# A change to a kernel

A Trainium2 kernel in raw Bass. Each change is traced through the code before it is run; then its result is given, and at the end why.

## The inputs

From the reference program:

~~~python
D_MODEL = 1024
BATCH = 1
SEQ = 256
DEPTH = 1
DN_HEADS = 8
DN_HEAD_DIM = 128
DN_WIDTH = DN_HEADS * DN_HEAD_DIM
DN_CONV = 4
DN_CHUNK = 64
MOBA_HEADS = 8
MOBA_HEAD_DIM = 128
MOBA_WIDTH = MOBA_HEADS * MOBA_HEAD_DIM
MOBA_BLOCK = 256
MOBA_TOPK = 3
MOBA_QCHUNK = 16
REL_BUCKETS = 32
REL_MAX_DIST = 2048
N_BRANCH = 2
SPLITS = (3 * DN_WIDTH, DN_WIDTH, DN_HEADS, DN_HEADS, 3 * MOBA_WIDTH, MOBA_WIDTH, N_BRANCH * D_MODEL)
D_IN_PROJ = sum(SPLITS)
NORM_EPS = 1e-6
NEG_INF = -1e30
kernel_name = 'hybrid_deltanet_moba_block'
_drawn_inputs = setup_inputs
def setup_inputs(seed: int = 0) -> dict:
    key = jax.random.key(seed)
    ks = jax.random.split(key, 12)
    f32 = jnp.float32
    x = jax.random.normal(ks[0], (BATCH, SEQ, D_MODEL), f32)
    norm_pre_w = 1.0 + 0.1 * jax.random.normal(ks[1], (D_MODEL,), f32)
    w_in = jax.random.normal(ks[2], (D_MODEL, D_IN_PROJ), f32) * D_MODEL ** -0.5
    b_gate = 0.1 * jax.random.normal(ks[3], (N_BRANCH * D_MODEL,), f32)
    conv_w = jax.random.normal(ks[4], (DN_CONV, 3 * DN_WIDTH), f32) * DN_CONV ** -0.5
    dn_a_log = jnp.log(jax.random.uniform(ks[5], (DN_HEADS,), f32, minval=1.0, maxval=16.0))
    dt = jnp.exp(jax.random.uniform(ks[6], (DN_HEADS,), f32, minval=math.log(1e-3), maxval=math.log(1e-1)))
    dn_dt_bias = dt + jnp.log(-jnp.expm1(-dt))
    dn_onorm_w = 1.0 + 0.1 * jax.random.normal(ks[7], (DN_HEAD_DIM,), f32)
    rel_bias = 0.5 * jax.random.normal(ks[8], (REL_BUCKETS, MOBA_HEADS), f32)
    w_branch = jax.random.normal(ks[9], (N_BRANCH, DN_WIDTH, D_MODEL), f32) * DN_WIDTH ** -0.5
    w_out = jax.random.normal(ks[10], (D_MODEL, D_MODEL), f32) * D_MODEL ** -0.5
    norm_post_w = 1.0 + 0.1 * jax.random.normal(ks[11], (D_MODEL,), f32)
    return {'x': x, 'norm_pre_w': norm_pre_w, 'w_in': w_in, 'b_gate': b_gate, 'conv_w': conv_w,
            'dn_a_log': dn_a_log, 'dn_dt_bias': dn_dt_bias, 'dn_onorm_w': dn_onorm_w,
            'rel_bias': rel_bias, 'w_branch': w_branch, 'w_out': w_out, 'norm_post_w': norm_post_w}
def setup_inputs(seed=0):
    import zlib
    import numpy as np
    out = dict(_drawn_inputs(seed))
    spreads = {}
    factors = {}
    for name, (base, spread) in spreads.items():
        noise = np.random.default_rng([zlib.crc32(name.encode()), seed]).standard_normal(out[name].shape)
        drawn = base * np.exp(spread * noise) if base else spread * noise
        out[name] = __import__('jax').numpy.asarray(drawn.astype(out[name].dtype))
    for name, factor in factors.items():
        out[name] = (out[name] * factor).astype(out[name].dtype)
    return out
~~~

## The kernel

This version passes the check below. Parts that the changes do not touch are left out, as marked.

~~~python
from contextlib import ExitStack
import numpy as np
import concourse.bass as bass
from concourse import mybir
F32 = mybir.dt.float32
F32R = mybir.dt.float32r
ALU = mybir.AluOpType
ACT = mybir.ActivationFunctionType
AX_X = mybir.AxisListType.X
P = 128
HALF = P // 2
D = 1024
SEQ = 256
NC = SEQ // P
KT = D // P
HEADS = 8
EPS = 1e-6
NEG_INF = -1e30
BUCKETS, MAX_DIST = 32, 2048
SCALE = float(P) ** -0.5
CONV = 4
BLK = 32
NBLK = P // BLK
SLOTS = 4
LEAD = 2
WARM = 7
FIRST = "KVKKVKKVKKVKVVVV"
K_TILES = [n for n, kind in enumerate(FIRST) if kind == "K"]
V_TILES = [n for n, kind in enumerate(FIRST) if kind == "V"]
EARLY = 12
GATES_A = len(FIRST)
HEAD0 = GATES_A + EARLY
PER_HEAD = 6
GATES_B = HEAD0 + HEADS * PER_HEAD
BRANCH0 = GATES_B + 2 * KT - EARLY
OUT0 = BRANCH0 + 2 * KT
TILES = OUT0 + KT
A0, A_STRIDE = 3 * HEAD0, 3 * PER_HEAD
U0, W0, UW_STRIDE = 99, 114, 18
TOKENS = {10: 0, 16: 1, 19: 2, 24: 3, 27: 4, 32: 5, 35: 6, 41: 7}
SIM = {28: 0, 29: 1, 30: 2, 31: 3, 36: 4, 37: 5, 42: 6, 43: 7}
E0 = 26
GATE_ROWS = [(60, 61), (72, 73), (88, 91), (3 * BRANCH0, 3 * BRANCH0 + 1)]
GATE_TANH = [62, 74, 94, 3 * BRANCH0 + 3]
M_TURN = 3 * BRANCH0 + 40
PAIRS = BLK // 2
STEPS = 18
SUB_AT = [56, 57, 57, 59, 60, 62, 63, 65, 66, 68, 71, 71, 72, 74, 75, 77, 79, 80]
COL_Q, COL_K, COL_V, COL_ZA = 0, D, 2 * D, 3 * D
COL_BD = 4 * D
COL_B = COL_BD + 2 * HEADS
HEAD_COLS = [COL_Q, COL_V, COL_B + D, COL_B, COL_ZA, COL_B + 3 * D]
COL_VB = COL_B + 2 * D
COL_GATE = COL_B + 4 * D
R_PRE, R_ON, ROWS = CONV * 24, CONV * 24 + 8, CONV * 24 + 9
C_ID, C_ONE, C_TRI, C_ALL = (P * i for i in range(4))
BIAS_W = 384
# ... lines 58 to 73 left out
def build(nc, x, norm_pre_w, w_in, b_gate, conv_w, dn_a_log, dn_dt_bias, dn_onorm_w, rel_bias, w_branch, w_out,
          norm_post_w, consts, onehot, out):
    with ExitStack() as ctx:
        def sb(name, shape, dt=F32):
            return ctx.enter_context(nc.sbuf_tensor(name, shape, dt))
        def sem(name):
            return ctx.enter_context(nc.semaphore(name))
        banks = ctx.enter_context(nc.psum_tensor("banks", [P, 8 * 512], F32))
        bank = [banks[:, 512 * i:512 * i + 512] for i in range(8)]
# ... lines 83 to 85 left out
        m_banks = [(bA, bB), (bank[0], bank[1])]
        raw = sb("raw", [P, SLOTS, D])
        w_hi = sb("w_hi", [P, SLOTS, D], F32R)
        w_lo = sb("w_lo", [P, SLOTS, D], F32R)
        xin = sb("xin", [P, NC, D])
        xn = res = xin
        cst = sb("cst", [P, C_ALL])
        relb = sb("relb", [BUCKETS + 1, HEADS])
# ... lines 94 to 102 left out
        bias = sb("bias", [P, HEADS, SEQ])
        tiny = sb("tiny", [P, 32])
        bd = sb("bd", [P, NC, 2 * HEADS])
        gt = sb("gt", [P, 12, NC, HEADS])
# ... lines 107 to 143 left out
        def two(start):
            return sub[:, start:start + 256].rearrange("p (c n) -> p c n", c=NC)
        u2, xl, oo, on = [two(0), two(256)], two(512), two(768), two(1024)
        v0, v0d, s1, r1, qs, v1 = (sub[:, 1280 + P * i:1280 + P * i + P] for i in range(6))
        def token_major(a):
            return a.rearrange("p k n -> p (k n)").rearrange("p (c n) -> p c n", c=NC)
# ... lines 150 to 164 left out
        bias_rows = nc.dram_tensor("bias_rows", [HEADS, BIAS_W], F32, kind="Internal").ap()
        g_rows = nc.dram_tensor("g_rows", [HEADS, SEQ], F32, kind="Internal").ap()
        m_blocks = nc.dram_tensor("m_blocks", [HEADS * NC, NBLK, BLK, BLK], F32, kind="Internal").ap()
        t_blocks = nc.dram_tensor("t_blocks", [HEADS * NC, NBLK, BLK, BLK], F32, kind="Internal").ap()
# ... lines 169 to 172 left out
        def tap(k, w, h):
            col = 24 * k + 8 * w + h
            return vec[:, col:col + 1]
        def one(a):
            return a.rearrange("p (a n) -> p a n", a=1)
        def chunks(a):
            return a.rearrange("p (c n) -> p c n", c=NC)
        def lo_done(n):
            return 2 if isinstance(n, int) and n == 0 else n + 3
        s_A = sem("s_A")
        s_A_p = sem("s_A_p")
# ... lines 184 to 225 left out
        s_gv = sem("s_gv")
        s_gz = sem("s_gz")
        s_hT = sem("s_hT")
        s_h_hi = sem("s_h_hi")
        s_h_lo = sem("s_h_lo")
        s_hi = sem("s_hi")
        s_vn = sem("s_vn")
        s_hot = sem("s_hot")
        s_ident = sem("s_ident")
        s_k0 = sem("s_k0")
        s_kact = sem("s_kact")
        s_ks_p = sem("s_ks_p")
        s_ksq = sem("s_ksq")
        s_kt_p = sem("s_kt_p")
        s_la = sem("s_la")
        s_lo = sem("s_lo")
        s_m_a = sem("s_m_a")
        s_m_b = sem("s_m_b")
        s_m_sum = sem("s_m_sum")
        s_m_turned = sem("s_m_turned")
        s_m_hi = sem("s_m_hi")
        s_m_lo = sem("s_m_lo")
        s_mdiag = sem("s_mdiag")
        s_lac = sem("s_lac")
        s_mx = sem("s_mx")
        s_nk = sem("s_nk")
        s_nmx = sem("s_nmx")
        s_o0_p = sem("s_o0_p")
        s_o1_p = sem("s_o1_p")
        s_o_f = sem("s_o_f")
        s_o_p = sem("s_o_p")
        s_o_r = sem("s_o_r")
        s_o_sq = sem("s_o_sq")
        s_o_t = sem("s_o_t")
        s_o_w = sem("s_o_w")
        s_on = sem("s_on")
        s_oo = sem("s_oo")
        s_ot_p = sem("s_ot_p")
        s_out = sem("s_out")
        s_pexp = sem("s_pexp")
        s_pn = sem("s_pn")
        s_post = sem("s_post")
        s_power = sem("s_power")
        s_pre_c = sem("s_pre_c")
        s_pre_r = sem("s_pre_r")
        s_pre_sq = [sem(f"s_pre_sq{c}") for c in range(NC)]
        s_pre_x = [sem(f"s_pre_x{c}") for c in range(NC)]
        s_pre_x0b = sem("s_pre_x0b")
        s_pre_x1a = sem("s_pre_x1a")
        s_pt = sem("s_pt")
        s_pt_p = sem("s_pt_p")
        s_pv_p = sem("s_pv_p")
        s_q_p = sem("s_q_p")
        s_qs = sem("s_qs")
        s_qs_p = sem("s_qs_p")
        s_qsq = sem("s_qsq")
        s_r1 = sem("s_r1")
        s_raw = [sem(f"s_raw{i}") for i in range(SLOTS)]
        s_relb = sem("s_relb")
        s_rnq = sem("s_rnq")
        s_rows = sem("s_rows")
# ... lines 287 to 328 left out
        def _(sp):
            for c in range(NC):
                sp.dma_start(xin[:, c, :], x[0, c * P:(c + 1) * P, :]).then_inc(s_x_in[c], 16)
            sp.dma_start(cst[:, 0:P], consts[:, 0:P]).then_inc(s_ident, 16)
            sp.dma_start(rows[0:R_PRE, :], conv_w.rearrange("k (t p) -> (k t) p", p=P)).then_inc(s_rows, 16)
            sp.dma_start(rows[R_PRE:R_ON, :], norm_pre_w.rearrange("(t p) -> t p", p=P)).then_inc(s_rows, 16)
            sp.dma_start(rows[R_ON:ROWS, :], dn_onorm_w.rearrange("(t p) -> t p", p=P)).then_inc(s_rows, 16)
            def load(n, t, src):
                if t % 2 == 0 and not (isinstance(n, int) and n < SLOTS):
                    sp.wait_ge(s_lo, n)
                slot = t % SLOTS
                sp.dma_start(raw[:, slot, :].rearrange("p (k n) -> p k n", k=src.shape[1]), src).then_inc(s_raw[slot], 16)
            def w_tile(col):
                return w_in[:, col:col + P].rearrange("(k p) n -> p k n", p=P)
            def first_load(n):
                kind, i = FIRST[n], FIRST[:n].count(FIRST[n])
                if kind == "K":
                    load(n, n, w_tile(COL_K + P * i))
                else:
                    col = COL_VB + 512 * (i // 4)
                    load(n, n, w_in[256 * (i % 4):256 * (i % 4) + 256, col:col + 512].rearrange("(k p) n -> p k n", p=P))
            def group_load(n, src):
                load(n, n, src.rearrange("(k p) n -> p k n", p=P))
            def gate_load(n, group, q):
                col = COL_GATE + 512 * group
                group_load(n, w_in[256 * q:256 * q + 256, col:col + 512])
            first_load(0)
            sp.dma_start(hot, onehot).then_inc(s_hot, 16)
            sp.dma_start(relb[0:BUCKETS, :], rel_bias).then_inc(s_hot, 16)
            first_load(1)
            sp.dma_start(cst[:, P:], consts[:, P:]).then_inc(s_cst, 16)
            sp.dma_start(wbd[:], w_in[:, COL_BD:COL_B].rearrange("(k p) n -> p k n", p=P)).then_inc(s_bd_w, 16)
            sp.dma_start(alog[:], dn_a_log.rearrange("(a n) -> a n", a=1).to_broadcast([P, HEADS])).then_inc(s_small, 16)
            sp.dma_start(dtb[:], dn_dt_bias.rearrange("(a n) -> a n", a=1).to_broadcast([P, HEADS])).then_inc(s_small, 16)
            for n in range(2, len(FIRST)):
                first_load(n)
                if n == 12:
                    sp.wait_ge(s_bd_p, 1)
                    for group in range(3):
                        part = b_gate[512 * group:512 * group + 512].rearrange("(a n) -> a n", a=1)
                        sp.dma_start(early_rows[group], part.to_broadcast([P, 512])).then_inc(s_rows_e, 16)
            for g in range(EARLY):
                gate_load(GATES_A + g, g // 4, g % 4)
            for h in range(HEADS):
                for t in range(PER_HEAD):
                    n = HEAD0 + PER_HEAD * h + t
                    load(n, n, w_tile(HEAD_COLS[t] + P * h))
            for g in range(EARLY, 2 * KT):
                gate_load(GATES_B + g - EARLY, g // 4, g % 4)
            for t in range(2 * KT):
                half, branch, q = t // 4 % 2, 1 - t // 8, t % 4
                group_load(BRANCH0 + t, w_branch[branch][256 * q:256 * q + 256, 512 * half:512 * half + 512])
            sp.wait_ge(s_pv_p, HEADS)
            sp.dma_start(post, norm_post_w.rearrange("(a n) -> a n", a=1).to_broadcast([P, D])).then_inc(s_post, 16)
            for k in range(KT):
                load(OUT0 + k, OUT0 + k, w_out[k * P:(k + 1) * P, :].rearrange("p (k n) -> p k n", k=1))
            for c in range(NC):
                load(TILES + c, TILES + c, x[0, c * P:(c + 1) * P, :].rearrange("p (k n) -> p k n", k=1))
            for c in range(NC):
                for e in range(2):
                    cols = slice(512 * e, 512 * e + 512)
                    sp.wait_ge(s_o_f, 2 * c + e + 1)
                    sp.dma_start(out[0, c * P:(c + 1) * P, cols], res[:, c, cols]).then_inc(s_out, 16)
            sp.wait_ge(s_out, 32 * NC)
        @block.gpsimd
        def _(pool):
            pool.memset(relb[BUCKETS:BUCKETS + 1, :], NEG_INF).then_inc(s_relb, 1)
            pool.wait_ge(s_relb, 1)
            pool.memset(tiny[:, 8:12], -0.5).then_inc(s_pre_r, 1)
            pool.wait_ge(s_pre_r, 1)
            pool.memset(power[:, 0], 0.5).then_inc(s_power, 1)
            pool.memset(power[:, 1], -1.0).then_inc(s_power, 1)
            pool.wait_ge(s_power, 2)
            pool.wait_ge(s_pre_sq[0], 1)
            pool.tensor_scalar(tiny[:, 0:1], tiny[:, 0:1], 1.0, EPS, ALU.mult, ALU.add).then_inc(s_pre_r, 1)
            pool.wait_ge(s_pre_sq[1], 2)
            pool.tensor_tensor(tiny[:, 1:2], tiny[:, 1:2], tiny[:, 4:5], ALU.add).then_inc(s_pre_r, 1)
            pool.wait_ge(s_pre_r, 3)
            pool.tensor_tensor(tiny[:, 2:4], tiny[:, 0:2], tiny[:, 8:10], ALU.pow).then_inc(s_pre_r, 1)
            pool.wait_ge(s_pre_r, 4)
            pool.wait_ge(s_hi, 1)
            for half in range(2):
                cols = slice(D // 2 * half, D // 2 * half + D // 2)
                pool.tensor_tensor(w_lo[:, 0, cols], raw[:, 0, cols], w_hi[:, 0, cols].bitcast(F32),
                                   ALU.subtract).then_inc(s_lo, 1)
                pool.wait_ge(s_lo, half + 1)
            pool.memset(T_all[:], 0.0).then_inc(s_T_zero, 1)
            pool.memset(t0, 0.0).then_inc(s_t_init, 1)
            pool.wait_ge(s_t_init, 1)
            for a in range(2):
                pool.memset(sub[HALF * a:HALF * a + HALF, D + a:D + 512:BLK + 2], 1.0).then_inc(s_t_init, 1)
                pool.wait_ge(s_t_init, a + 2)
            pool.wait_ge(s_T_zero, 1)
            def norms(q):
                heads = slice(2 * q, 2 * q + 2)
                pool.wait_ge(s_ksq, 4 * q + 4)
                pool.tensor_scalar(tk[:, 0, :, heads], ssqk[:, :, heads], 0.25, EPS, ALU.mult, ALU.add).then_inc(s_nk, 1)
                pool.wait_ge(s_nk, 2 * q + 1)
                pool.tensor_tensor(tk[:, 1, :, heads], tk[:, 0, :, heads], power[:, 1], ALU.pow).then_inc(s_nk, 1)
                pool.wait_ge(s_nk, 2 * q + 2)
                pool.tensor_tensor(tab[:, 0:2, heads], tk[:, 1, :, heads], gt[:, 11, :, heads], ALU.mult).then_inc(s_sig, 1)
                pool.wait_ge(s_sig, 2 * q + 1)
                pool.tensor_tensor(tab[:, 6, heads], tab[:, 0, heads], tab[:, 8, heads], ALU.mult).then_inc(s_sig, 1)
                pool.wait_ge(s_sig, 2 * q + 2)
            def value_norms(q):
                heads = slice(2 * q, 2 * q + 2)
                pool.tensor_tensor(tab[:, 2:4, heads], tk[:, 0, :, heads], power[:, 0], ALU.pow).then_inc(s_vn, 1)
                pool.wait_ge(s_vn, q + 1)
            def mask_decay(half):
                pool.wait_ge((s_E_in, s_E_in2)[half], 16)
                part = E_all[:, 4 * half:4 * half + 4].rearrange("p h c n -> p (h c) n")
                pool.affine_select(part, part, [[0, 4 * NC], [1, P]], ALU.is_ge, NEG_INF, base=0,
                                   channel_multiplier=-1).then_inc(s_Em, 1)
                pool.wait_ge(s_Em, half + 1)
            def store_blocks():
                pool.wait_ge(s_la, 8)
                for b in range(NBLK):
                    part = slice(BLK * b, BLK * b + BLK)
                    pool.dma_start(m_blocks[0:8, b].rearrange("a r n -> r a n"),
                                   la_all[part, 0:4, :, part].rearrange("p h c n -> p (h c) n")
                                   ).then_inc(s_M_out, 16)
            def load_blocks():
                pool.wait_ge(s_M_out, 16 * NBLK)
                for a in range(2):
                    lane = HALF * a + BLK * 0
                    pool.dma_start(m0[lane:lane + BLK, :], m_blocks[0:8].rearrange(
                        "a b r n -> (a b) (r n)")).then_inc(s_M_in, 16)
# ... lines 456 to 471 left out
            pool.wait_ge(s_ga, 4)
            pool.tensor_scalar(tiny[:, 24:32], tiny[:, 16:24], -1.0, 0.0, ALU.mult, ALU.add).then_inc(s_gs, 1)
            pool.wait_ge(s_gs, 7)
            for c in range(NC):
                pool.tensor_tensor(gt[:, 7, c], gt[:, 10, c], tiny[:, 24:32], ALU.mult).then_inc(s_gs, 1)
                pool.wait_ge(s_gs, 8 + c)
            pool.wait_ge(s_brow, 1)
# ... lines 479 to 507 left out
            for b in range(NBLK):
                part = slice(BLK * b, BLK * b + BLK)
                pool.dma_start(T_all[part, :, :, part].rearrange("p h c n -> p (h c) n"),
                               t_blocks[:, b].rearrange("a r n -> r a n")).then_inc(s_T_in, 16)
            def q_norm(g):
                pool.wait_ge(s_qsq, 2 * g + 2)
                pool.tensor_scalar(rnq[:, g % 2, :], ssq[:], 4 * EPS, EPS * P, ALU.add, ALU.mult).then_inc(s_rnq, 1)
                pool.wait_ge(s_rnq, g + 1)
            def o_norm(g):
                pool.wait_ge(s_so, 2 * g + 2)
                pool.tensor_tensor(so[:, 2:4], so[:, 0:2], rnq[:, g % 2, :], ALU.add).then_inc(s_f, 1)
                pool.wait_ge(s_f, 2 * g + 1)
                pool.tensor_tensor(so[:, 6:8], so[:, 2:4], tiny[:, 8:10], ALU.pow).then_inc(s_f, 1)
                pool.wait_ge(s_f, 2 * g + 2)
            def compact(g):
                if g >= 2:
                    pool.wait_ge(s_x_p, 2 * g - 2)
                la = la_all[:, g]
                pool.tensor_copy(lac[:, g % 2, 0, :].rearrange("p (b c x) -> p b c x", b=2, c=NC),
                                 la.rearrange("p c (b x) -> p b c x", b=2)[:, :, :, BLK:HALF]).then_inc(s_lac, 1)
                pool.tensor_copy(lac[:, g % 2, 1, :].rearrange("p (c x) -> p c x", c=NC), la[:, :, HALF:]).then_inc(s_lac, 1)
                pool.wait_ge(s_lac, 2 * g + 2)
            compact(0)
            compact(1)
            q_norm(0)
            for g in range(HEADS):
                if g == HEADS - 1:
                    pool.wait_ge(s_sc, 2 * HEADS)
                    pool.dma_start(late_rows, b_gate[1536:2048].rearrange("(a n) -> a n", a=1).to_broadcast([P, 512])
                                   ).then_inc(s_rows_l, 16)
                o_norm(g)
                if g + 1 < HEADS:
                    q_norm(g + 1)
                if g + 2 < HEADS:
                    compact(g + 2)
            pool.memset(tiny[:, 14:15], 4 * EPS).then_inc(s_pre_c, 1)
            pool.wait_ge(s_pre_c, 1)
            for c in range(NC):
                pool.wait_ge(s_o_sq, 2 * c + 1)
                pool.tensor_tensor(tiny[:, 28 + c:29 + c], tiny[:, 24 + 2 * c:25 + 2 * c], tiny[:, 14:15],
                                   ALU.add).then_inc(s_o_t, 1)
                pool.wait_ge(s_o_t, 2 * c + 1)
                pool.wait_ge(s_o_sq, 2 * c + 2)
                pool.tensor_tensor(tiny[:, 28 + c:29 + c], tiny[:, 28 + c:29 + c],
                                   tiny[:, 25 + 2 * c:26 + 2 * c], ALU.add).then_inc(s_o_t, 1)
                pool.wait_ge(s_o_t, 2 * c + 2)
                pool.tensor_tensor(tiny[:, 30 + c:31 + c], tiny[:, 28 + c:29 + c], tiny[:, 8:9],
                                   ALU.pow).then_inc(s_o_r, 1)
                pool.wait_ge(s_o_r, c + 1)
        @block.scalar
        def _(sa):
            ac = nc.scalar.activation
            def split_hi(n, t, turn):
                sa.wait_ge(s_raw[t % SLOTS], 16 * turn)
                if not (isinstance(n, int) and n < SLOTS):
                    sa.wait_ge(s_tile, n - SLOTS + 1)
                nc.scalar.copy(w_hi[:, t % SLOTS, :], raw[:, t % SLOTS, :]).then_inc(s_hi, 1)
            sa.wait_ge(s_x_in[0], 16)
            ac(flat_bias[:, 0:D], xin[:, 0, :], ACT.Square, scale=D ** -0.5, accum_out=tiny[:, 0:1]).then_inc(s_pre_sq[0], 1)
            sa.wait_ge(s_x_in[1], 16)
            ac(flat_bias[:, D:D + D // 2], xin[:, 1, 0:D // 2], ACT.Square, scale=D ** -0.5,
               accum_out=tiny[:, 1:2]).then_inc(s_pre_sq[1], 1)
            sa.wait_ge(s_pre_r, 4)
            ac(xn[:, 0, 0:D // 2], xin[:, 0, 0:D // 2], ACT.Copy, scale=tiny[:, 2:3]).then_inc(s_pre_x[0], 1)
            ac(xn[:, 1, D // 2:], xin[:, 1, D // 2:], ACT.Copy, scale=tiny[:, 3:4]).then_inc(s_pre_x[1], 1)
            sa.wait_ge(s_vec, 1)
            for k in range(KT):
                sa.wait_ge(s_hT, k + 1)
                ac(h_hi[:, k, :], x_T[k], ACT.Copy, scale=vec[:, R_PRE + k:R_PRE + k + 1]).then_inc(s_h_hi, 1)
            sa.wait_ge(s_hi, 1)
            split_hi(1, 1, 1)
            sa.wait_ge(s_bd_w, 16)
            nc.scalar.copy(wbd2[:, :, 0:2 * HEADS], wbd[:]).then_inc(s_bd_hi, 1)
            def gates(S):
                if S == 7:
                    sa.wait_ge(s_bd, 1)
                    ac(gt[:, 0], bd[:, :, 0:HEADS], ACT.Tanh, scale=0.5).then_inc(s_ga, 1)
                    sa.wait_ge(s_gv, 2)
                    ac(gt[:, 2], gt[:, 1], ACT.Abs).then_inc(s_ga, 1)
                    sa.wait_ge(s_ga, 2)
                    ac(gt[:, 3], gt[:, 2], ACT.Exp, scale=-1.0).then_inc(s_ga, 1)
                    sa.wait_ge(s_small, 32)
                    ac(tiny[:, 16:24], alog[:], ACT.Exp).then_inc(s_ga, 1)
                    sa.wait_ge(s_gs, 1)
                    ac(gt[:, 5], gt[:, 4], ACT.Ln).then_inc(s_ga, 1)
# ... lines 593 to 596 left out
            def decay(i):
                h, c = i // NC, i % NC
                sa.wait_ge(s_Em, h // 4 + 1)
                ac(E_all[:, h, c, :], E_all[:, h, c, :], ACT.Exp, bias=ng[:, c, h:h + 1]).then_inc(s_E, 1)
            def key_front(j, s):
                a = j % 2
                if s == 0:
                    sa.wait_ge(s_tile, K_TILES[j] + 1)
                    if j >= 2:
                        sa.wait_ge(s_kact, j - 1)
                    ac(acc[:, a, :], bank[a][:, 0:SEQ], ACT.Copy, scale=tap(CONV - 1, 1, j)).then_inc(s_tap0, 1)
                elif s == 2:
                    sa.wait_ge(s_tap, 3 * j + 3)
                    ac(tacc[:, a, :], acc[:, a, :], ACT.Tanh, scale=0.5).then_inc(s_tanh, 1)
            def key_tokens(j):
                sa.wait_ge(s_kt_p, j + 1)
                ps = bD[:, 0:256]
                for c in range(NC):
                    if j or c:
                        sa.wait_ge(s_ksq, 2 * j + c)
                    ac(junk[:, 0:P], ps[:, P * c:P * c + P], ACT.Square,
                       accum_out=ssqk[:, c, j:j + 1]).then_inc(s_ksq, 1)
                nc.scalar.copy(k0_all[:, j, :], ps[:, 0:P]).then_inc(s_k0, 1)
            def value_front(i):
                group, c = i // NC, i % NC
                if c == 0:
                    sa.wait_ge(s_vg_p, group + 1)
                else:
                    sa.wait_ge(s_tile, V_TILES[4 * group + 3] + 1)
                nc.scalar.copy(vtok_all[:, c, 512 * group:512 * group + 512],
                               ((bE, bF), (bB, bE))[group][c]).then_inc(s_vtok, 1)
            def store_blocks():
                sa.wait_ge(s_la, 16)
                for b in range(NBLK):
                    part = slice(BLK * b, BLK * b + BLK)
                    sa.dma_start(m_blocks[8:16, b].rearrange("a r n -> r a n"),
                                   la_all[part, 4:8, :, part].rearrange("p h c n -> p (h c) n")
                                   ).then_inc(s_M_out2, 16)
            def load_blocks():
                sa.wait_ge(s_M_out2, 16 * NBLK)
                for a in range(2):
                    lane = HALF * a + BLK * 1
                    sa.dma_start(m0[lane:lane + BLK, :], m_blocks[8:16].rearrange(
                        "a b r n -> (a b) (r n)")).then_inc(s_M_in2, 16)
            def gate_tanh(group):
                sa.wait_ge(s_gate_b, 2 * group + 2)
                ac(th[group], th[group], ACT.Tanh, scale=0.5).then_inc(s_gate_th, 1)
            def m_parts(half, b):
                sa.wait_ge(s_m_turned, half + 1)
                k = 4 * half + 2 * b
                nc.scalar.copy(m_hi[:, k:k + 2, :], m_banks[half][b].rearrange("p (k n) -> p k n", k=2)).then_inc(s_m_hi, 1)
            def front(h, s):
                n = HEAD0 + PER_HEAD * h + s // 3 - 1
                t, ps = s // 3 - 1, bank[n % 2][:, 0:SEQ]
                if s == 8:
                    sa.wait_ge(s_tap, 24 + 6 * h + 6)
                    ac(tacc[:], acc[:], ACT.Tanh, scale=0.5).then_inc(s_tanh, 1)
                if s % 3:
                    return
                sa.wait_ge(s_tile, n + 1)
                if t < 2:
                    if t == 0:
                        sa.wait_ge(s_kact, HEADS)
                        if h:
                            sa.wait_ge(s_act, h)
                    ac(acc[:, t, :], ps, ACT.Copy, scale=tap(CONV - 1, 2 * t, h)).then_inc(s_tap0, 1)
                elif t < 4:
                    if t == 2 and h:
                        sa.wait_ge(s_sc_p, h)
                    nc.scalar.copy(bT[:, t - 2, :], ps).then_inc(s_bT, 1)
                else:
                    if h:
                        sa.wait_ge(s_gz, 2 * (h - 1) + t - 3)
                    ac(tz[:, t - 4, :], ps, ACT.Tanh, scale=0.5).then_inc(s_tz, 1)
            def stage_a(g, s):
                vb = vb2[:, g % 2]
                if s == 13:
# ... lines 674 to 677 left out
                    for c in range(NC):
                        ac(vb[:, c, :], bA[:, P * c:P * c + P], ACT.Copy, scale=tab[:, 2 + c, g:g + 1]).then_inc(s_vb, 1)
                    sa.wait_ge(s_q_p, g + 1)
                    if g:
# ... lines 682 to 692 left out
                elif s == 19:
                    sa.wait_ge(s_rsum, g + 1)
                    ac(sc[:, 0:256], sc[:, 0:256], ACT.Copy, scale=mx[:, 6:7]).then_inc(s_pn, 1)
                    ac(sc[:, 256:384], sc[:, 256:384], ACT.Copy, scale=mx[:, 7:8]).then_inc(s_pn, 1)
                elif s == 22:
                    sa.wait_ge(s_pt_p, g + 1)
# ... lines 699 to 702 left out
            def stage_w(g, s):
                if s == 1:
                    sa.wait_ge(s_v0_p, g + 1)
                    ac(v0d, bE[:, 0:P], ACT.Copy, scale=tab[:, 6, g:g + 1]).then_inc(s_v0, 1)
                    ac(v0, bE[:, 0:P], ACT.Copy, scale=tab[:, 0, g:g + 1]).then_inc(s_v0, 1)
                elif s == 4:
                    sa.wait_ge(s_s1_p, g + 1)
                    nc.scalar.copy(s1, bE[:, 0:P]).then_inc(s_s1, 1)
                elif s == 5:
                    sa.wait_ge(s_oo, 2 * g + 1)
                    if g:
                        sa.wait_ge(s_so, 2 * g)
                    ac(junk[:, 256:384], oo[:, 0, :], ACT.Square, scale=P ** -0.5, accum_out=so[:, 0:1]).then_inc(s_so, 1)
                elif s == 7:
                    sa.wait_ge(s_qs_p, g + 1)
                    ac(qs, bF[:, P:2 * P], ACT.Copy, scale=tab[:, 7, g:g + 1]).then_inc(s_qs, 1)
                elif s == 10:
                    sa.wait_ge(s_v1_p, g + 1)
                    ac(v1, bE[:, 0:P], ACT.Copy, scale=tab[:, 1, g:g + 1]).then_inc(s_v1, 1)
                elif s == 14:
                    sa.wait_ge(s_oo, 2 * g + 2)
                    sa.wait_ge(s_so, 2 * g + 1)
                    ac(junk[:, 256:384], oo[:, 1, :], ACT.Square, scale=P ** -0.5,
                       accum_out=so[:, 1:2]).then_inc(s_so, 1)
                elif s == 16:
                    sa.wait_ge(s_f, 2 * g + 2)
                    for c in range(NC):
                        ac(on[:, c, :], oo[:, c, :], ACT.Copy, scale=so[:, 6 + c:7 + c]).then_inc(s_on, 1)
                elif s == 20:
                    sa.wait_ge(s_ya32, g + 1)
                    nc.scalar.copy(y_hi[:, 0, g:g + 1, :], one(y32[:, 0, :])).then_inc(s_yhi_a, 1)
            for S in range(3 * OUT0):
# ... lines 735 to 743 left out
                for group in range(2):
                    done = 3 * V_TILES[4 * group + 3] + 3
                    if S in (done, done + 1):
                        value_front(2 * group + S - done)
                for g in range(HEADS):
                    stage_w(g, S - W0 - UW_STRIDE * g)
                    stage_a(g, S - A0 - A_STRIDE * g)
                    if 3 <= S - A0 - A_STRIDE * g < 3 + A_STRIDE:
                        front(g, S - A0 - A_STRIDE * g)
                if S == 47:
                    store_blocks()
                elif S == 50:
                    load_blocks()
                for group in range(4):
                    if S == GATE_TANH[group]:
                        gate_tanh(group)
                if S in (M_TURN + 1, M_TURN + 2):
                    m_parts(0, S - M_TURN - 1)
                if part == 1:
                    split_hi(n + LEAD, n + LEAD, (n + LEAD) // SLOTS + 1)
            for k in range(KT - LEAD):
                split_hi(OUT0 + k + LEAD, k + LEAD, (OUT0 + k + LEAD) // SLOTS + 1)
                if k == 2:
                    for b in range(2):
                        m_parts(1, b)
            for b in range(2 * NC):
                sa.wait_ge(s_o_p, b + 1)
                ac(squares, bank[2 + b], ACT.Square, scale=D ** -0.5,
                   accum_out=tiny[:, 24 + b:25 + b]).then_inc(s_o_sq, 1)
                sa.wait_ge(s_o_sq, b + 1)
        @block.vector
        def _(ve):
            v = nc.vector
            def split_lo(n, t):
                ve.wait_ge(s_hi, n + 1)
                if not (isinstance(n, int) and n < SLOTS):
                    ve.wait_ge(s_tile, n - SLOTS + 1)
                cols = slice(0, D)
                v.tensor_tensor(w_lo[:, t % SLOTS, cols], raw[:, t % SLOTS, cols],
                                w_hi[:, t % SLOTS, cols].bitcast(F32), ALU.subtract).then_inc(s_lo, 1)
            v.memset(acc[:, 0, :], 0.0).then_inc(s_zero, 1)
            ve.wait_ge(s_x_in[1], 16)
            v.tensor_tensor_reduce(flat_bias[:, D + D // 2:2 * D], xin[:, 1, D // 2:],
                                   xin[:, 1, D // 2:], 1.0 / D, EPS, ALU.mult, ALU.add, tiny[:, 4:5]).then_inc(s_pre_sq[1], 1)
            ve.wait_ge(s_vec_p, 1)
            v.tensor_copy(vec[:], bank[7][:, 0:ROWS]).then_inc(s_vec, 1)
            ve.wait_ge(s_pre_r, 4)
            v.tensor_scalar(xn[:, 1, 0:D // 2], xin[:, 1, 0:D // 2], tiny[:, 3:4], None, ALU.mult).then_inc(s_pre_x1a, 1)
            v.tensor_scalar(xn[:, 0, D // 2:], xin[:, 0, D // 2:], tiny[:, 2:3], None, ALU.mult).then_inc(s_pre_x0b, 1)
            ve.wait_ge(s_raw[0], 16)
            v.tensor_copy(w_hi[:, 0, :], raw[:, 0, :]).then_inc(s_hi, 1)
            ve.wait_ge(s_vec, 1)
            def first_lo(n, half, signal):
                cols = slice(D // 2 * half, D // 2 * half + D // 2)
                ve.wait_ge(s_hi, n + 1)
                v.tensor_tensor(w_lo[:, n, cols], raw[:, n, cols], w_hi[:, n, cols].bitcast(F32),
                                ALU.subtract).then_inc(signal, 1)
            for k in range(KT):
                ve.wait_ge(s_h_hi, k + 1)
                v.scalar_tensor_tensor(out=h_lo[:, k, :], in0=x_T[k], scalar=vec[:, R_PRE + k:R_PRE + k + 1],
                                       in1=h_hi[:, k, :].bitcast(F32), op0=ALU.mult, op1=ALU.subtract).then_inc(s_h_lo, 1)
# ... lines 805 to 811 left out
            def gates(S):
# ... lines 813 to 827 left out
                elif S == 9:
                    ve.wait_ge(s_ga, 5)
                    ve.wait_ge(s_gs, 7)
                    for c in range(NC):
                        v.tensor_tensor(gt[:, 5, c], gt[:, 5, c], tiny[:, 24:32], ALU.mult).then_inc(s_gv, 1)
                    ve.wait_ge(s_gs, 9)
                    ve.wait_ge(s_gv, 4)
# ... lines 835 to 842 left out
            def conv(ps, a, w, h, base, taps):
                for i in taps:
                    if i > 1:
                        ve.wait_ge(s_tap, base + i - 1)
                    v.scalar_tensor_tensor(out=acc[:, a, i:], in0=ps[:, 0:SEQ - i], scalar=tap(CONV - 1 - i, w, h),
                                           in1=acc[:, a, i:], op0=ALU.mult, op1=ALU.add).then_inc(s_tap, 1)
            def key_front(j, s):
                a = j % 2
                if s == 0:
                    ve.wait_ge(s_tap0, j + 1)
                    conv(bank[a], a, 1, j, 3 * j, (1, 2))
                elif s == 1:
                    conv(bank[a], a, 1, j, 3 * j, (3,))
                elif s == 3:
                    ve.wait_ge(s_tanh, j + 1)
                    v.scalar_tensor_tensor(out=kT_all[:, j, :], in0=tacc[:, a, :], scalar=1.0, in1=acc[:, a, :],
                                           op0=ALU.add, op1=ALU.mult).then_inc(s_kact, 1)
            def similarity(j):
                if j % 2 == 0:
                    ve.wait_ge(s_sig, j + 1)
                ve.wait_ge(s_E, 2 * j + 2)
                ve.wait_ge(s_G_p, j + 1)
                for c in range(NC):
                    ps = (bA, bC)[j % 2][:, P * c:P * c + P]
                    v.scalar_tensor_tensor(out=la_all[:, j, c, :], in0=ps, scalar=tab[:, c, j:j + 1],
                                           in1=E_all[:, j, c, :], op0=ALU.mult, op1=ALU.mult).then_inc(s_la, 1)
            def blocks(start, size):
                return sub[:, start:start + 2 * 528].rearrange("p (b x) -> p b x", b=2)[:, :, 0:size]
            def substitution(i):
# ... lines 872 to 889 left out
                if i in (8, 9):
                    low, count, m, cols, k, width = 0, 16, 4 * i - 24, 4, 16, 8 * i - 56
                else:
                    b, q = (1, i) if i < 8 else (0, i - 10)
                    low, count = (16 * b + 13 - 2 * q, 2) if q < 7 else (16 * b, 1)
                    m, k = low // 2, low
                    cols, width = PAIRS - m, 16 * b + 16 - low
                term = products[:, 0:count * cols * width].rearrange("p (r m k) -> p r m k", r=count, m=cols)
                rows_m = m0.rearrange("p (r a k) -> p r a k", r=BLK, a=1)[:, low:low + count, :, k:k + width]
                solved = t0.rearrange("p (a m) k -> p a m k", a=1)[:, :, m:m + cols, k:k + width]
                shape = [P, count, cols, width]
                v.tensor_tensor(term, solved.to_broadcast(shape), rows_m.to_broadcast(shape), ALU.mult).then_inc(s_sub, 1)
                ve.wait_ge(s_sub, 2 * i + 1)
                v.tensor_reduce(t0.rearrange("p m k -> p k m")[:, low:low + count, m:m + cols], term, AX_X,
                                ALU.add).then_inc(s_sub, 1)
            def front(h, s):
                n = HEAD0 + PER_HEAD * h + s // 3 - 1
                t, ps = s // 3 - 1, bank[n % 2]
                if t < 2 and s % 3 < 2:
                    base = 24 + 6 * h + 3 * t
                    if s % 3 == 0:
                        ve.wait_ge(s_tap0, HEADS + 2 * h + t + 1)
                    conv(ps, t, 2 * t, h, base, ((1, 2), (3,))[s % 3])
                elif s == 9:
# ... lines 914 to 919 left out
                    v.scalar_tensor_tensor(out=act[:, h % 2], in0=tacc[:], scalar=1.0, in1=acc[:], op0=ALU.add,
                                           op1=ALU.mult).then_inc(s_act, 1)
                elif t >= 4 and s % 3 == 0:
                    ve.wait_ge(s_tz, 2 * h + t - 3)
                    v.scalar_tensor_tensor(out=(gza[:, h % 2, :] if t == 4 else gzb[:]), in0=tz[:, t - 4, :], scalar=1.0,
# ... lines 925 to 963 left out
            def stage_u(g, s):
                U, T = u2[g % 2], T_all[:, g]
# ... lines 966 to 1025 left out
            def gate_front(group, c):
                if group < 3:
                    ve.wait_ge(s_rows_e, 48)
                else:
                    ve.wait_ge(s_rows_l, 16)
                if c == 0:
                    ve.wait_ge(s_gate_p, group + 1)
                else:
                    ve.wait_ge(s_tile, GATES_A + 4 * group + 4 if group < 3 else BRANCH0)
                v.tensor_tensor(th[group][:, c, :], gate_banks[group][c], early_rows[group] if group < 3 else late_rows,
                                ALU.add).then_inc(s_gate_b, 1)
            def branch_done(group, c):
                if c == 0:
                    ve.wait_ge(s_branch_p, group + 1)
                else:
                    ve.wait_ge(s_tile, BRANCH0 + 4 * group + 4)
            def second_branch(half):
                ve.wait_ge(s_gate_th, (3, 4)[half])
                for c in range(NC):
                    branch_done(half, c)
                    part = th[2 + half][:, c, :]
                    v.scalar_tensor_tensor(out=part, in0=part, scalar=1.0, in1=branch_banks[half][c], op0=ALU.add,
                                           op1=ALU.mult).then_inc(s_m_b, 1)
            def first_branch(half):
                if half:
                    ve.wait_ge(s_m_turned, 1)
                for c in range(NC):
                    branch_done(2 + half, c)
                    part = th[half][:, c, :]
                    v.scalar_tensor_tensor(out=part, in0=part, scalar=1.0, in1=branch_banks[2 + half][c], op0=ALU.add,
                                           op1=ALU.mult).then_inc(s_m_a, 1)
                    ve.wait_ge(s_m_a, 2 * half + c + 1)
                    ve.wait_ge(s_m_b, 2 * half + c + 1)
                    v.tensor_tensor(m_tok[c], th[2 + half][:, c, :], part, ALU.add).then_inc(s_m_sum, 1)
            def m_rest(half):
                for b in range(2):
                    ve.wait_ge(s_m_hi, 2 * half + b + 1)
                    k = 4 * half + 2 * b
                    v.tensor_tensor(m_lo[:, k:k + 2, :], m_banks[half][b].rearrange("p (k n) -> p k n", k=2),
                                    m_hi[:, k:k + 2, :].bitcast(F32), ALU.subtract).then_inc(s_m_lo, 1)
# ... lines 1066 to 1072 left out
                for g in range(HEADS):
                    stage_w(g, S - W0 - UW_STRIDE * g)
                    stage_u(g, S - U0 - UW_STRIDE * g)
                    stage_a(g, S - A0 - A_STRIDE * g)
                    if 3 <= S - A0 - A_STRIDE * g < 3 + A_STRIDE:
                        front(g, S - A0 - A_STRIDE * g)
                for i in range(STEPS):
                    if SUB_AT[i] == S:
                        substitution(i)
                for group in range(4):
                    if S in GATE_ROWS[group]:
                        gate_front(group, GATE_ROWS[group].index(S))
                for half in range(2):
                    if S == 3 * (BRANCH0 + 4 * half + 4):
                        second_branch(half)
                if S == 3 * (BRANCH0 + 12):
                    first_branch(0)
                if S == M_TURN + 2:
                    m_rest(0)
                if part == 2:
                    split_lo(n + LEAD, n + LEAD)
            first_branch(1)
            for k in range(KT - LEAD):
                split_lo(OUT0 + k + LEAD, k + LEAD)
                if k == 2:
                    m_rest(1)
            ve.wait_ge(s_post, 16)
            for c in range(NC):
                for e in range(2):
                    cols = slice(512 * e, 512 * e + 512)
                    ve.wait_ge(s_o_sq, 2 * c + e + 1)
                    v.tensor_tensor(res[:, c, cols], bank[2 + 2 * c + e], post[:, cols], ALU.mult).then_inc(s_o_w, 1)
                ve.wait_ge(s_o_w, 2 * c + 2)
                ve.wait_ge(s_o_r, c + 1)
                ve.wait_ge(s_raw[c], 16 * (TILES // SLOTS + 1))
                for e in range(2):
                    cols = slice(512 * e, 512 * e + 512)
                    v.scalar_tensor_tensor(out=res[:, c, cols], in0=res[:, c, cols], scalar=tiny[:, 30 + c:31 + c],
                                           in1=raw[:, c, cols], op0=ALU.mult, op1=ALU.add).then_inc(s_o_f, 1)
        @block.tensor
        def _(pe):
            mm = nc.tensor.matmul
            tp = nc.tensor.transpose
            pe.wait_ge(s_zero, 1)
            for n in range(WARM):
                if n == WARM - 1:
                    pe.wait_ge(s_rows, 48)
                    pe.wait_ge(s_ident, 16)
                    tp(bank[7][:, 0:ROWS], rows[0:ROWS, :], ident[0:ROWS, 0:ROWS]).then_inc(s_vec_p, 1)
                mm(bank[6][:, 0:SEQ], acc[:, 0, 0:P], acc[:, 0, :], start=True, stop=True)
            def turn(c, k):
                block = tp(x_T[k][:, P * c:P * c + P], xn[:, c, P * k:P * k + P], ident)
                if c == 1:
                    block.then_inc(s_hT, 1)
            pe.wait_ge(s_pre_x[0], 1)
            for k in range(4):
                turn(0, k)
            pe.wait_ge(s_pre_x1a, 1)
            for k in range(4):
                turn(1, k)
            pe.wait_ge(s_pre_x0b, 1)
            pe.wait_ge(s_pre_x[1], 1)
            for k in range(4, 6):
                if k == 5:
                    pe.wait_ge(s_vec, 1)
                for c in range(NC):
                    turn(c, k)
            def gates(S):
                if S == 4:
                    pe.wait_ge(s_bd_s, 1)
                    pe.wait_ge(s_h_lo, KT)
                    for k in range(KT):
                        for h_part in (h_hi, h_lo):
                            last = mm(bA[0:4 * HEADS, 0:SEQ], wbd2[:, k, :], h_part[:, k, :],
                                      start=k == 0 and h_part is h_hi, stop=k == KT - 1 and h_part is h_lo)
                    last.then_inc(s_bd_m, 1)
                elif S == 6:
# ... lines 1150 to 1186 left out
            def third(n, t, part, right_hi, right_lo, out_bank=None):
                ps = bank[t % 2 if out_bank is None else out_bank][:, 0:SEQ]
                slot = t % SLOTS
                if part == 0:
                    pe.wait_ge(s_hi, n + 1)
                elif part == 2:
                    pe.wait_ge(s_lo, lo_done(n))
                for k in range(KT):
                    w = (w_lo if part == 2 else w_hi)[:, slot, P * k:P * k + P]
                    r = (right_lo if part == 1 else right_hi)[:, k, :]
                    last = mm(ps, w, r, start=part == 0 and k == 0, stop=part == 2 and k == KT - 1)
                if part == 2:
                    last.then_inc(s_tile, 1)
            def value_third(n, part):
                i, slot = V_TILES.index(n), n % SLOTS
                group, q = i // 4, i % 4
                if part == 0:
# ... lines 1204 to 1206 left out
                for kk in range(2):
                    for c in range(NC):
                        if group == 1 and q == 0 and part == 0 and kk == 0 and c == 1:
                            pe.wait_ge(s_vtok, 1)
                        left = (h_lo if part == 1 else h_hi)[:, 2 * q + kk, P * c:P * c + P]
                        right = (w_lo if part == 2 else w_hi)[:, slot, 512 * kk:512 * kk + 512]
                        last = mm(((bE, bF), (bB, bE))[group][c], left, right, start=q == 0 and kk == 0 and part == 0,
                                  stop=q == 3 and kk == 1 and part == 2)
                        if q == 3 and kk == 1 and part == 2 and c == 0:
                            last.then_inc(s_vg_p, 1)
                if part == 2:
# ... lines 1218 to 1234 left out
            def group_third(n, part, left_hi, left_lo, banks, done):
                q, slot = n % 4, n % SLOTS
                if part == 0:
                    pe.wait_ge(s_hi, n + 1)
                elif part == 2:
                    pe.wait_ge(s_lo, lo_done(n))
                for kk in range(2):
                    for c in range(NC):
                        left = (left_lo if part == 1 else left_hi)[:, 2 * q + kk, P * c:P * c + P]
                        right = (w_lo if part == 2 else w_hi)[:, slot, 512 * kk:512 * kk + 512]
                        last = mm(banks[c], left, right, start=q == 0 and kk == 0 and part == 0,
                                  stop=q == 3 and kk == 1 and part == 2)
                        if q == 3 and kk == 1 and part == 2 and c == 0:
                            last.then_inc(done, 1)
                if part == 2:
                    last.then_inc(s_tile, 1)
            def gate_third(n, part):
                group = (n - GATES_A) // 4 if n < HEAD0 else 3
                if part == 0 and n % 4 == 0:
                    if group == 0:
                        pe.wait_ge(s_tap, 3 * HEADS)
# ... lines 1256 to 1264 left out
            def branch_third(n, part):
                group = (n - BRANCH0) // 4
                branch = 1 - group // 2
                if part == 0 and n % 4 == 0:
                    if group == 0:
                        pe.wait_ge(s_gz, 2 * HEADS)
# ... lines 1271 to 1282 left out
            def turn_m(half):
                pe.wait_ge(s_m_sum, 2 * half + 2)
                if half == 0:
                    pe.wait_ge(s_gate_b, 8)
                for k in range(4):
                    for c in range(NC):
                        last = tp(m_banks[half][k // 2][:, SEQ * (k % 2) + P * c:SEQ * (k % 2) + P * c + P],
                                  m_tok[c][:, P * k:P * k + P], ident)
                last.then_inc(s_m_turned, 1)
            def key_tokens(j):
                pe.wait_ge(s_kact, j + 1)
                if j:
                    pe.wait_ge(s_k0, j)
                else:
                    pe.wait_ge(s_h_lo, KT)
                for c in range(NC):
                    last = tp(bD[:, P * c:P * c + P], kT_all[:, j, P * c:P * c + P], ident)
                last.then_inc(s_kt_p, 1)
            def similarity(j):
                if j >= 2:
                    pe.wait_ge(s_la, 2 * (j - 1))
                else:
                    pe.wait_ge(s_gc, 3)
                for c in range(NC):
                    k = kT_all[:, j, P * c:P * c + P]
                    last = mm((bA, bC)[j % 2][:, P * c:P * c + P], k, k, start=True, stop=True)
                last.then_inc(s_G_p, 1)
# ... lines 1310 to 1349 left out
            def stage_u(g, s):
                U, T = u2[g % 2], T_all[:, g]
# ... lines 1352 to 1404 left out
            for S in range(3 * OUT0):
# ... lines 1406 to 1417 left out
                if n == 0:
                    if part == 0:
                        first_tile()
                elif n < GATES_A and FIRST[n] == "V":
                    value_third(n, part)
                elif GATES_A <= n < HEAD0 or GATES_B <= n < BRANCH0:
# ... lines 1424 to 1430 left out
            def out_products(k, c, e):
                for m, w in ((m_hi, w_hi), (m_hi, w_lo), (m_lo, w_hi)):
                    last = mm(bank[2 + 2 * c + e], m[:, k, P * c:P * c + P],
                              w[:, (OUT0 + k) % SLOTS, 512 * e:512 * e + 512],
                              start=k == 0 and m is m_hi and w is w_hi, stop=k == KT - 1 and m is m_lo)
                return last
            for k in range(KT - SLOTS):
                pe.wait_ge(s_hi, OUT0 + k + 1)
                pe.wait_ge(s_lo, lo_done(OUT0 + k))
# ... lines 1440 to 1447 left out
            for c in range(NC):
                for halves in ((range(2),) if c == 0 else ((0,), (1,))):
                    for k in range(KT - SLOTS, KT):
                        if c == 0:
                            pe.wait_ge(s_hi, OUT0 + k + 1)
                            pe.wait_ge(s_lo, lo_done(OUT0 + k))
                            pe.wait_ge(s_m_lo, k // 2 + 1)
                        for e in halves:
                            last = out_products(k, c, e)
                            if k == KT - 1:
                                last.then_inc(s_o_p, 1)
_INS = ['x', 'norm_pre_w', 'w_in', 'b_gate', 'conv_w', 'dn_a_log', 'dn_dt_bias', 'dn_onorm_w', 'rel_bias',
        'w_branch', 'w_out', 'norm_post_w']
def kernel(**inputs):
# ... lines 1462 to 1466 left out
    for name, a in [(n, np.ascontiguousarray(inputs[n])) for n in _INS] + [("consts", consts), ("onehot", onehot)]:
        arrays[f"in_{name}_dram"] = a
        args.append(nc.dram_tensor(f"in_{name}_dram", a.shape, mybir.dt.from_np(a.dtype), kind="ExternalInput").ap())
    args.append(nc.dram_tensor("out_0_dram", (1, SEQ, D), F32, kind="ExternalOutput").ap())
# ... lines 1471 to 1474 left out
~~~

## The check

Each version is built for the chip and then run in the instruction-level simulator with its race detector on. The run must end, and the outputs must be finite and agree with the reference within bounds. A version can fail by a data race, a semaphore race, a deadlock, NaN or inf, wrong values, a read of memory that it has not written, or a refusal by the build. The simulator fills memory that was never written with NaN and refuses most reads of bytes that still belong to an earlier tile. The race detector takes semaphore waits and drains, with what follows from them, as order. Queue order serves between TensorE's matmuls and transposes, except in the row-tile case below; on another engine it does not order a compute instruction's write after an earlier compute instruction's read, whatever the distance. It also counts as data races, when nothing orders them, two engines on one PSUM bank and 32-partition quadrant, reads included; two matmuls from different row tiles of one tiling mode into one bank and quadrant; and two Pool instructions in which different Q7 cores both read or both write the same 16 partitions, the cores being counted from each operand's start partition. A wait on an engine's compute instruction covers its earlier compute instructions. Most reads of SBUF or PSUM bytes last written under another tensor's name are refused, padding included.

## Change 1, to the kernel above

~~~diff
--- before.py
+++ after.py
@@ -253,6 +253,9 @@
         s_o0_p = sem("s_o0_p")
         s_o1_p = sem("s_o1_p")
         s_o_f = sem("s_o_f")
+        s_o_d = sem("s_o_d")
+        s_o_m = sem("s_o_m")
+        s_o_e = sem("s_o_e")
         s_o_p = sem("s_o_p")
         s_o_r = sem("s_o_r")
         s_o_sq = sem("s_o_sq")
@@ -388,6 +391,8 @@
                 for e in range(2):
                     cols = slice(512 * e, 512 * e + 512)
                     sp.wait_ge(s_o_f, 2 * c + e + 1)
+                    if c == 1 and e == 1:
+                        sp.wait_ge(s_o_e, 1)
                     sp.dma_start(out[0, c * P:(c + 1) * P, cols], res[:, c, cols]).then_inc(s_out, 16)
             sp.wait_ge(s_out, 32 * NC)
         @block.gpsimd
@@ -546,14 +551,13 @@
                 pool.wait_ge(s_o_sq, 2 * c + 1)
                 pool.tensor_tensor(tiny[:, 28 + c:29 + c], tiny[:, 24 + 2 * c:25 + 2 * c], tiny[:, 14:15],
                                    ALU.add).then_inc(s_o_t, 1)
-                pool.wait_ge(s_o_t, 2 * c + 1)
-                pool.wait_ge(s_o_sq, 2 * c + 2)
-                pool.tensor_tensor(tiny[:, 28 + c:29 + c], tiny[:, 28 + c:29 + c],
-                                   tiny[:, 25 + 2 * c:26 + 2 * c], ALU.add).then_inc(s_o_t, 1)
-                pool.wait_ge(s_o_t, 2 * c + 2)
-                pool.tensor_tensor(tiny[:, 30 + c:31 + c], tiny[:, 28 + c:29 + c], tiny[:, 8:9],
+                pool.wait_ge(s_o_d, c + 1)
+                pool.tensor_tensor(tiny[:, 30 + c:31 + c], tiny[:, 16 + c:17 + c], tiny[:, 8:9],
                                    ALU.pow).then_inc(s_o_r, 1)
                 pool.wait_ge(s_o_r, c + 1)
+            pool.wait_ge(s_o_m, 1)
+            pool.wait_ge(s_raw[1], 16 * (TILES // SLOTS + 1))
+            pool.tensor_tensor(res[:, 1, D - 256:], res[:, 1, D - 256:], raw[:, 1, D - 256:], ALU.add).then_inc(s_o_e, 1)
         @block.scalar
         def _(sa):
             ac = nc.scalar.activation
@@ -771,6 +775,9 @@
                 ac(squares, bank[2 + b], ACT.Square, scale=D ** -0.5,
                    accum_out=tiny[:, 24 + b:25 + b]).then_inc(s_o_sq, 1)
                 sa.wait_ge(s_o_sq, b + 1)
+            sa.wait_ge(s_o_w, 4)
+            sa.wait_ge(s_o_r, 2)
+            ac(res[:, 1, D - 256:], res[:, 1, D - 256:], ACT.Copy, scale=tiny[:, 31:32]).then_inc(s_o_m, 1)
         @block.vector
         def _(ve):
             v = nc.vector
@@ -1100,13 +1107,17 @@
             for c in range(NC):
                 for e in range(2):
                     cols = slice(512 * e, 512 * e + 512)
-                    ve.wait_ge(s_o_sq, 2 * c + e + 1)
+                    ve.wait_ge(s_o_p, 2 * c + e + 1)
                     v.tensor_tensor(res[:, c, cols], bank[2 + 2 * c + e], post[:, cols], ALU.mult).then_inc(s_o_w, 1)
+                ve.wait_ge(s_o_sq, 2 * c + 2)
+                ve.wait_ge(s_o_t, c + 1)
+                v.tensor_tensor(tiny[:, 16 + c:17 + c], tiny[:, 28 + c:29 + c], tiny[:, 25 + 2 * c:26 + 2 * c],
+                                ALU.add).then_inc(s_o_d, 1)
                 ve.wait_ge(s_o_w, 2 * c + 2)
                 ve.wait_ge(s_o_r, c + 1)
                 ve.wait_ge(s_raw[c], 16 * (TILES // SLOTS + 1))
                 for e in range(2):
-                    cols = slice(512 * e, 512 * e + 512)
+                    cols = slice(512 * e, D - 256 if c and e else 512 * e + 512)
                     v.scalar_tensor_tensor(out=res[:, c, cols], in0=res[:, c, cols], scalar=tiny[:, 30 + c:31 + c],
                                            in1=raw[:, c, cols], op0=ALU.mult, op1=ALU.add).then_inc(s_o_f, 1)
         @block.tensor
~~~

### Trace

1. The hunks, in order.
- Hunk 1 adds the semaphores `s_o_d`, `s_o_m`, `s_o_e`.
- Hunk 2 (SP): the store of `res[:, 1, 512:1024]` also waits for `s_o_e >= 1`.
- Hunk 3 (Pool): the second add and the waits `s_o_t >= 2c+1`, `s_o_sq >= 2c+2`, `s_o_t >= 2c+2` are removed. The pow now reads `tiny[:, 16+c]` after `s_o_d >= c+1`. A final add of `raw[:, 1, 768:]` into `res[:, 1, 768:]` waits on `s_o_m` and `s_raw[1]` and raises `s_o_e`.
- Hunk 4 (ScalarE): after `s_o_w >= 4` and `s_o_r >= 2`, a Copy scales `res[:, 1, 768:]` by `tiny[:, 31:32]` and raises `s_o_m`.
- Hunk 5 (VectorE): the reads of `bank[2 + 2c + e]` wait on `s_o_p` in place of `s_o_sq`. A new add writes `tiny[:, 16+c]` and raises `s_o_d`. The last `scalar_tensor_tensor` shrinks to columns 512:768.

2. Who touches banks 2 to 5 in the tail. TensorE writes `bank[2 + 2 * c + e]` in `out_products`. It raises `s_o_p` at `k == KT - 1`, once per (c, e): value 1 for bank 2, 2 for bank 3, 3 for bank 4, 4 for bank 5. ScalarE runs `sa.wait_ge(s_o_p, b + 1)` and then `ac(squares, bank[2 + b], ACT.Square, ...)` with `.then_inc(s_o_sq, 1)`. VectorE runs `v.tensor_tensor(res[:, c, cols], bank[2 + 2 * c + e], post[:, cols], ALU.mult)`. Both read the whole 512 columns of the bank on all 128 partitions, so all four quadrants are shared.

3. Is the VectorE read ordered after TensorE's write? For c=0, e=0 it waits `s_o_p >= 1`; for c=0, e=1, `>= 2`; for c=1, e=1, `>= 4`. Each increment sits on the last matmul into that bank. The Trainium skill's page "PSUM — Partial Sum Buffer" states that matmuls start and complete in program order. The write-to-read edge holds through `last.then_inc(s_o_p, 1)`.

4. Is the VectorE read ordered against the ScalarE read of the same bank? In the passing code `ve.wait_ge(s_o_sq, 2 * c + e + 1)` placed it after the Square of that bank. That line is the one replaced. The trips:
- c=0, e=0, bank 2: ScalarE waits `s_o_p >= 1`. VectorE waits `s_post >= 16` and `s_o_p >= 1`. VectorE's last earlier waits on ScalarE are `s_hi` in `split_lo` and `s_m_hi` in `m_rest`; both come from ScalarE instructions issued before the Square loop, so they do not cover the Square. ScalarE has no wait on `s_o_w` before its Square; `sa.wait_ge(s_o_w, 4)` comes only after the loop.
- c=0, e=1, bank 3: both engines wait only `s_o_p >= 2`. The new `ve.wait_ge(s_o_sq, 2 * c + 2)` stands after both reads of the chunk, so it comes too late.
- c=1, e=0, bank 4: VectorE has by then seen `s_o_sq >= 2`, which covers the Squares of banks 2 and 3 only. The Square of bank 4 is increment 3.
- c=1, e=1, bank 5: the same gap; increment 4 is awaited only after the read.
The same page on PSUM states that two engines on one bank and quadrant collide even when both only read, and that colliding reads return wrong data. The check counts this pair as a data race. Four unordered ScalarE/VectorE pairs exist, and the first is on bank 2.

5. The Pool and VectorE chain for the norm. Pool writes `tiny[:, 28+c]` after `s_o_sq >= 2c+1` and raises `s_o_t` once per chunk, so it reaches 1 and then 2. `ve.wait_ge(s_o_t, c + 1)` matches this new count. VectorE also reads `tiny[:, 25 + 2c]`, the accumulator of Square b = 2c+1, which is covered by `s_o_sq >= 2c+2`: 2 for c=0 and 4 for c=1. The sum equals the old one: `tiny[24+2c] + 4*EPS + tiny[25+2c]`. All operands are `[128, 1]` fp32 in SBUF and start at partition 0.

6. Does the write to `tiny[:, 16:18]` overtake an older user? ScalarE wrote `tiny[:, 16:24]` in `gates`. Pool read it in `pool.tensor_scalar(tiny[:, 24:32], tiny[:, 16:24], ...)` and then waited `s_gs >= 7` on it. VectorE's wait on `s_o_t` is a wait on a later Pool instruction, which covers that read. Any further readers would lie in `gates`, which is partly left out. On the printed lines `ve.wait_ge(s_o_t, c + 1)` closes this.

7. The pow's neighbours on Pool. The dropped `s_o_t` self-wait followed the first add. The pow now waits `s_o_d >= c+1`, which follows VectorE's add, which in turn follows `s_o_t >= c+1`. The order survives through VectorE. The pow writes `tiny[:, 30]` and `tiny[:, 31]`. Their older reader on VectorE, the multiply by `tiny[:, 24:32]` in `gates`, precedes the instruction that raises `s_o_d`, so that wait covers it.

8. The split of the last quarter. For c=1, e=1, `cols` is `slice(512, 768)`; for the other three trips it is the full half. ScalarE scales `res[:, 1, 768:1024]` after `s_o_w >= 4`, which is the multiply of bank 5, and after `s_o_r >= 2`, which is the pow into `tiny[:, 31]`. Pool adds `raw[:, 1, 768:]` after `s_o_m >= 1`. TILES is 16+12+48+4+16+8 = 104, so load 105 goes to slot 1. It is the 27th load there, and 16 × 27 = 432 = `16 * (TILES // SLOTS + 1)`. Pool's operands are all in SBUF with start partition 0, so each Q7 core stays on its own partitions. VectorE writes 512:768 meanwhile, which is disjoint. SP stores 512:1024 after `s_o_f >= 4` and `s_o_e >= 1`. The values match the old formula, `res * scale + raw`.

9. Can the new waits form a cycle? For c=0 the chain is `s_o_sq` 1, `s_o_t` 1, then `s_o_sq` 2, `s_o_d` 1, `s_o_r` 1. For c=1 it is `s_o_sq` 3, `s_o_t` 2, `s_o_sq` 4, `s_o_d` 2, `s_o_r` 2, `s_o_m` 1, `s_o_e` 1. ScalarE finishes all four Squares before it waits on VectorE or Pool, so every count is reached. Each new semaphore has a single producer engine. `s_o_d` 2 cannot land before Pool passes its wait for 1, since it depends on `s_o_t` 2. Three more semaphores are a small growth; the total cannot be formed because declarations are left out.

10. Weighing. Steps 3 and 5 to 9 close on printed waits, and the arithmetic is unchanged. Step 4 does not close: no semaphore links ScalarE's Square of `bank[2]` with VectorE's multiply from `bank[2]`, and the gap exists on every schedule. It is met at the start of the tail, before any of the new instructions run. The forecast is a data race, a PSUM bank conflict between ScalarE and VectorE on bank 2.

Verdict before the run: it fails with a data race (chance of passing: 3 in 100).

### Result

The version failed with a data race.

~~~text
PsumBankConflict: PSUM bank conflict (core 0): Activation READ(banks) and the earlier DVE READ(banks) both use PSUM bank 2, partitions 0-31, and nothing orders them: the earlier instruction is DVE instruction #543 and engine Activation is only synchronized with DVE instructions through #542.
Prior Instruction I-2686 : DVE TensorTensor wait:S[s_o_p]>=1 out=[dt.float32@xin_set:[[2048, 128], [1, 512]]] in=[dt.float32@banks_set+1024:[[4096, 128], [1, 512]], dt.float32@vtok_all_set:[[2048, 128], [1, 512]]] op=AluOpType.mult  update:S[s_o_w]++1
Current Instruction I-1451 : ACT Activation wait:S[s_o_p]>=1 out=[dt.float32@T_all_set:[[2048, 128], [1, 512]], dt.float32@tiny_set+24:[[32, 128], [1, 1]]] in=[dt.float32@banks_set+1024:[[4096, 128], [1, 512]], 0, 0.03125, 0] func=ActivationFunctionType.Square  update:S[s_o_sq]++1
~~~

## Trying a fix

Step 4 found this: the message's two readers of PSUM bank 2, DVE instruction #543 and the Activation Square, wait alike on `s_o_p` >= 1. A repair must order each pair across all four banks; restoring the `s_o_sq` wait does so and keeps the split last quarter.

~~~diff
--- before.py
+++ after.py
@@ -1108,5 +1108,5 @@
                 for e in range(2):
                     cols = slice(512 * e, 512 * e + 512)
-                    ve.wait_ge(s_o_p, 2 * c + e + 1)
+                    ve.wait_ge(s_o_sq, 2 * c + e + 1)
                     v.tensor_tensor(res[:, c, cols], bank[2 + 2 * c + e], post[:, cols], ALU.mult).then_inc(s_o_w, 1)
                 ve.wait_ge(s_o_sq, 2 * c + 2)
~~~

Each multiply now follows the Square of its own bank, and that Square follows the matmuls, so banks 2 to 5 close. ScalarE waits on `s_o_w` only after its four Squares, so no cycle forms. The remaining risk is a second fault in the new chain: the reuse of `tiny[:, 16:18]`, as any further readers would lie in `gates`, which is partly left out. The waits on `s_o_d`, `s_o_m` and `s_o_e` close on printed lines, so a pass is likely. Chance of passing: 92 in 100.

The patched version passed the check.

The run confirms the restored `s_o_sq` wait, the original line, under the check; the patched version was not run on a chip. It cures the fault and gives up the overlap of each multiply with the Square of its own bank. The split last quarter and the moved add stay. `ve.wait_ge(s_o_sq, 2 * c + 2)` now repeats the wait of the e=1 trip. Making each Square wait for its multiply through `s_o_w` would order the pairs too (not run).

## Why change 1 failed

The deciding rule is in the Trainium skill's page "PSUM — Partial Sum Buffer": two engines on one bank and 32-partition quadrant collide even when both only read. Before the change, `ve.wait_ge(s_o_sq, 2 * c + e + 1)` placed each multiply after the Square of its bank.

On a chip the results could be wrong: that page reports an error status and wrong data when such reads overlap in time.

The trace in hindsight. Step 4 decided it and holds: it saw that the replaced wait was the order between the two readers and named the bank of the first pair. Step 6 left open possible readers of `tiny[:, 16:18]` in the left-out part of `gates`, and step 9 could not total the semaphores. The patched version keeps that write under the same `s_o_t` wait and the same three new semaphores, so the pass settles both doubts for the check. No second fault showed. The message reports only the pair on bank 2; the restored wait orders the pairs on banks 3 to 5 too.

To carry over. When a PSUM reader's wait is moved from another reading engine's semaphore to the matmul's semaphore, check whether the old wait was also what kept ScalarE and VectorE off the same bank and quadrant. Reads of one bank and quadrant by two engines need an order between them as well, direct or through other waits.
